# A change to a kernel

A Trainium2 kernel in raw Bass for eight cores. Each change is traced through the code before it is run; then its result is given, and at the end why.

## The inputs

From the reference program:

~~~python
D_MODEL = 1024
BATCH = 8
SEQ = 2048
DEPTH = 4
N_MIXERS = 3
N_A_LAYERS = (DEPTH + 2) // 3
N_B_LAYERS = (DEPTH + 1) // 3
N_C_LAYERS = DEPTH // 3
A_CHUNK = 128
A_GROUPS = 8
A_WIDTH = 3 * D_MODEL
A_GROUP_DIM = A_WIDTH // A_GROUPS
B_WIDTH = D_MODEL
B_WINDOWS = (2, 4, 8, 16)
B_GROUPS = len(B_WINDOWS)
B_GROUP_DIM = B_WIDTH // B_GROUPS
C_WIDTH = D_MODEL
C_KERNEL = 31
MLP_HIDDEN = 4 * D_MODEL
EPS = 1e-6
kernel_name = "interleaved_gmlp_pool_conformer_trunk"
def setup_inputs(seed: int = 0) -> dict:
    key = jax.random.key(seed)
    ks = iter(jax.random.split(key, 32))
    def nrm(shape, scale):
        return jax.random.normal(next(ks), shape, jnp.float32) * scale
    def gain(shape, noise=0.05):
        return 1.0 + nrm(shape, noise)
    na, nb, nc = N_A_LAYERS, N_B_LAYERS, N_C_LAYERS
    return {
        "x": nrm((BATCH, SEQ, D_MODEL), 1.0),
        "norm_mix": gain((DEPTH, D_MODEL)),
        "norm_mlp": gain((DEPTH, D_MODEL)),
        "norm_final": gain((D_MODEL,)),
        "a_w_in": nrm((na, D_MODEL, 2 * A_WIDTH), D_MODEL ** -0.5),
        "a_b_in": nrm((na, 2 * A_WIDTH), 0.01),
        "a_vn_g": gain((na, A_WIDTH)),
        "a_vn_b": nrm((na, A_WIDTH), 0.01),
        "a_w_s": nrm((na, A_GROUPS, A_CHUNK, A_CHUNK), A_CHUNK ** -0.5),
        "a_b_s": gain((na, A_GROUPS, A_CHUNK), 0.1),
        "a_w_out": nrm((na, A_WIDTH, D_MODEL), A_WIDTH ** -0.5),
        "b_w_in": nrm((nb, D_MODEL, B_WIDTH), D_MODEL ** -0.5),
        "b_w_grp": nrm((nb, B_GROUPS, B_GROUP_DIM, B_GROUP_DIM), B_GROUP_DIM ** -0.5),
        "b_b_grp": nrm((nb, B_GROUPS, B_GROUP_DIM), 0.01),
        "b_scale": gain((nb, B_WIDTH), 0.1),
        "b_w_out": nrm((nb, B_WIDTH, D_MODEL), B_WIDTH ** -0.5),
        "c_w_in": nrm((nc, D_MODEL, 2 * C_WIDTH), D_MODEL ** -0.5),
        "c_w_dw": nrm((nc, C_KERNEL, C_WIDTH), C_KERNEL ** -0.5),
        "c_b_dw": nrm((nc, C_WIDTH), 0.01),
        "c_ln_g": gain((nc, C_WIDTH)),
        "c_ln_b": nrm((nc, C_WIDTH), 0.01),
        "c_w_out": nrm((nc, C_WIDTH, D_MODEL), C_WIDTH ** -0.5),
        "m_w1": nrm((DEPTH, D_MODEL, MLP_HIDDEN), D_MODEL ** -0.5),
        "m_w2": nrm((DEPTH, MLP_HIDDEN, D_MODEL), MLP_HIDDEN ** -0.5),
    }
~~~

## The kernel

This version passes the check below. Parts that the changes do not touch are left out, as marked.

~~~python
import numpy as np
from contextlib import ExitStack
import concourse.bass as bass
import concourse.mybir as mybir
from concourse.bass_utils import run_bass_kernel_spmd
F32 = mybir.dt.float32
F32R = mybir.dt.float32r
BF16 = mybir.dt.bfloat16
AF = mybir.ActivationFunctionType
ALU = mybir.AluOpType
DSIZE = {F32: 4, F32R: 4, BF16: 2}
D = 1024
KC = 8
AW = 3072
ACJ = 24
HID = 4096
EPS = 1e-6
# ... lines 18 to 46 left out
def build_pvec(inp):
    pv = np.zeros((128, NPCOL), dtype=np.float32)
    def put(name, v):
        c = _cols(v)
        pv[:, PCOLS[name]:PCOLS[name] + c.shape[1]] = c
# ... lines 52 to 60 left out
    put("b_scale", inp["b_scale"][0])
    pv[:, PCOLS["c_mask"]:PCOLS["c_mask"] + 8] = np.arange(128)[:, None] % 8 == np.arange(8)[None, :]
# ... lines 63 to 68 stand in the diff
        self.lo, self.hi = lo, hi
        self.w = set()
        self.r = set()
        self.subs = []
        self.dead = False
        if lo is not None:
            keep = []
            for o in Res.live:
                if o.lo < hi and lo < o.hi:
                    self.r |= o.used()
                    o.kill()
                    if o.lo < lo:
                        keep.append(Res._rest(o, o.lo, lo))
                    if o.hi > hi:
                        keep.append(Res._rest(o, hi, o.hi))
                else:
                    keep.append(o)
            keep.append(self)
            Res.live = keep
    def used(self):
        u = self.w | self.r
        for x in self.subs:
            u |= x.used()
        return u
    def kill(self):
        self.dead = True
        for x in self.subs:
            x.kill()
    @staticmethod
    def _rest(o, lo, hi):
        n = Res()
        n.lo, n.hi, n.r, n.dead = lo, hi, o.used(), True
        return n
    def split(self, n):
# ... lines 103 to 109 stand in the diff
class Lazy:
    def __init__(self, bank, f):
        self.bank, self.f = bank, f
    def get(self):
        return self.f(self.bank.phys)
class Bank(Res):
    def __init__(self):
        super().__init__()
        self.refs = []
        self.phys = None
    def v(self, f=lambda t: t[:]):
        return Lazy(self, f)
def _r(a):
    return a.get() if isinstance(a, Lazy) else a
def I(_method, *args, **kwargs):
# ... lines 125 to 130 stand in the diff
class Sched:
    ENGS = ("pe", "act", "dve", "pool", "sp")
# ... lines 133 to 143 left out
    def op(self, eng, fns, rd=(), wr=(), cost=0.1, dma=None, nbytes=0, table=None, after=(), tag="", port=False):
# ... lines 145 to 147 left out
        o.i, o.eng, o.fns, o.cost, o.dma, o.nbytes, o.table, o.tag = len(self.ops), eng, fns, cost, dma, nbytes, table, tag
        o.port = port or (eng == "pool" and dma is None)
# ... lines 150 to 186 left out
        order = {e: [] for e in self.ENGS}
# ... lines 188 to 277 left out
        self.order = order
        self.total = max(o.end for o in ops)
    def emit(self, block, banks):
# ... lines 281 to 331 left out
        def play(eng):
            def body(e):
# ... lines 334 to 337 left out
                for lst, o in plan[eng]:
# ... lines 339 to 345 left out
                    o.fns[-1](e).then_inc(sems[o.pos], 1 if o.dma is None else 16)
# ... lines 347 to 359 left out
def c_pe(n, cols=512):
    return n * (cols * 0.4167 + 1.5) * 1e-3 if cols >= 256 else n * 0.06
# ... lines 362 to 375 stand in the diff
    NT = S // 512
    nc = bass.Bass("TRN2", target_bir_lowering=False)
    es = ExitStack()
    Res.live = []
    sc = Sched(nc, es)
    kinds = sorted(set(l % 3 for l in layers))
    dram = {}
    def din(name, shape):
        dram[name] = nc.dram_tensor(name, list(shape), F32, kind="ExternalInput").ap()
# ... lines 385 to 396 left out
    if 2 in kinds:
# ... lines 398 to 400 left out
        din("c_b_dw", (D,))
        din("c_w_out", (1, 2, 128, 4096))
# ... lines 403 to 409 stand in the diff
    used = {}
    def place(name, shape, dt, off, nres):
        used[name] = used.get(name, 0) + 1
# ... lines 413 to 416 left out
    def pers(name, shape, dt, nres=1):
        t, rs, size = place(name, shape, dt, cur[0], nres)
        cur[0] += (size + 31) // 32 * 32
        return t, rs
    X_OFF = cur[0]
    xT, x_r = pers("xT", (128, KC, S), F32, KC * NT)
    x_part = {}
    def xr(kc, tt, cs=slice(0, 512)):
        return x_part[(kc, tt, cs.start)] if cs.stop - cs.start < 512 else x_r[kc * NT + tt]
# ... lines 426 to 430 left out
    pv, (pv_res,) = pers("pv", (128, NPCOL), F32)
    onesr, (onesr_res,) = pers("onesr", (128, 128), F32R)
# ... lines 433 to 440 stand in the diff
        sqb.append((t, nc.alloc_sbuf_tensor_at(f"sqr{i}", [128, 512], F32R, offset=r.lo), r))
    sacc, (sacc_r,) = pers("sacc", (128, 512), F32)
    acc1, (acc1_r,) = pers("acc", (128, 512), F32R)
    rsb = [pers(f"rs{i}", (128, 512), F32) for i in range(2)]
    Z0 = cur[0]
    def zone(name, shape, dt, off, nres=1):
        return place(name, shape, dt, Z0 + off, nres)[:2]
    def xzone(name, shape, dt, off, nres=1):
# ... lines 449 to 452 left out
    last_load = [None]
    w_ops = []
    def take_slot():
        i = ring_n[0] % NSLOT
        ring_n[0] += 1
        return ring[i]
    def load_w(name, idx, blk, view, after=(), parts=1):
        a, b = view
        t, r, key = take_slot()
        n = a * b // parts
        rs = r.split(parts) if parts > 1 else [r]
        for i in range(parts):
            last_load[0] = sc.op("pool", I("dma_start", out=t[:, i * n:(i + 1) * n], in_=dram[name][idx, blk, :, i * n:(i + 1) * n],
                                           max_dma_last_dim=8192), wr=[rs[i]], cost=0.95,
                                 dma=key if i == 0 else sc.dma_key(f"{name}_{idx}_{blk}_{i}"), nbytes=512 * n, after=after[i] if parts > 1 and after else after, tag="load")
            w_ops.append(last_load[0])
        return t[:, 0:a * b].rearrange("p (a b) -> p a b", a=a), rs if parts > 1 else r
    def sp_dma(name, out, in_, rd=(), wr=(), nbytes=0, after=()):
        return sc.op("sp", I("dma_start", out=out, in_=in_), rd=rd, wr=wr, cost=0.06, dma=sc.dma_key(name),
                     nbytes=nbytes, after=after, tag=name)
    sp_dma("params", pv[:], dram["pvec"], wr=[pv_res], nbytes=128 * NPCOL * 4)
    first_x = []
    def load_x(tt, qs=range(4), after=()):
# ... lines 476 to 481 left out
        for tt in range(1, NT):
            load_x(tt)
    sc.op("dve", I("memset", onesf[:], 1.0), wr=[onesf_res])
    sc.op("dve", I("tensor_scalar", out=onesr[:], in0=onesf[:], scalar1=1.0 / D, scalar2=None, op0=ALU.mult),
          rd=[onesf_res], wr=[onesr_res])
# ... lines 487 to 509 stand in the diff
              rd=rd + [eps_res], wr=wr, cost=c_act(n), table="lnexp", tag="ln")
        sc.op("act", I("activation", out=out, in_=out, func=AF.Exp, scale=-0.5), wr=wr, cost=c_act(n), table="lnexp", tag="exp")
# ... lines 512 to 514 left out
    def warm(n, after=()):
        bk = Bank()
        sc.op("pe", [MM(bk.v(lambda t: t[:, 0:128]), sel[:], sel[:], True, True) for _ in range(n)], rd=[sel_res], wr=[bk], cost=c_pe(n, 128),
              after=after, tag="warm")
    def rms(tt, dst=None, mode="pool", cs=slice(0, 512), after=()):
# ... lines 520 to 523 left out
        bk = Bank()
# ... lines 525 to 550 left out
    def scale_x(kc, tt, gcol, out, wr, eng):
        if eng == "act":
            return sc.op("act", I("activation", out=out, in_=xs(kc, tt), func=AF.Copy, scale=pv[:, gcol + kc:gcol + kc + 1]),
                  rd=[xr(kc, tt), pv_res], wr=wr, cost=c_act(), tag="xg")
# ... lines 555 to 659 stand in the diff
            self.gcol = PCOLS[f"norm_mix{l}"]
            self.bucol, self.vgcol, self.vbcol = PCOLS[f"a_bu{ia}"], PCOLS[f"a_vng{ia}"], PCOLS[f"a_vnb{ia}"]
            self.h = [None] * NT
# ... lines 663 to 671 stand in the diff
            wmb, (wmb_r,) = self.wmb = zone("a_wmb", (128, 8, 128), BF16, SM_OFF + 12 * KB)
            ws, (ws_r,) = zone("a_ws", (128, 8, 128), F32, off)
# ... lines 674 to 680 left out
            for half in range(2):
# ... lines 682 to 684 left out
                for cj in range(half * 12, half * 12 + 12):
                    g = cj // 3
                    j = g - half * 4
# ... lines 688 to 700 stand in the diff
                xv_r = [Res(X_OFF + vp * 4 * S + 4096 + c * 1024, X_OFF + vp * 4 * S + 5120 + c * 1024) for c in range(4) for vp in range(6)]
            def vr(tt, c, vp):
# ... lines 703 to 866 left out
            for tt in range(NT):
                if not first or tt not in (pair or (0,)):
                    for vp in range(6):
# ... lines 870 to 877 stand in the diff
                USP(tt)
# ... lines 879 to 881 left out
                elif pair and tt == 1:
                    load_x(2, (3,), after=last_sp)
# ... lines 884 to 889 stand in the diff
        def __init__(self, l):
            self.gcol = PCOLS[f"norm_mix{l}"]
            self.h = [None] * NT
            self.rs = {}
# ... lines 894 to 914 stand in the diff
                sc.op("act", I("activation", out=wgs[:, k, :], in_=wg[:, k, :], func=AF.Copy, scale=pv[:, bscol + k:bscol + k + 1]),
                      rd=[wg_r, pv_res], wr=[wgs_r[k]], cost=c_act(256), tag="wgs")
# ... lines 917 to 932 left out
            for hh in range(2):
                w_, wr_ = wo[hh]
                for j in range(4):
                    dc = hh * 4 + j
                    sc.op("pe", [MM(bk.v(lambda t, dc=dc: t[:, 2 * dc:2 * dc + 2]), w_[:, ec, j * 128:(j + 1) * 128], bp[:, ec, :],
# ... lines 938 to 961 stand in the diff
                hT, hr = h[tt]
                for hh in range(2):
                    w_, wr_ = load_w("b_w_in", 0, hh, (8, 512))
# ... lines 965 to 981 left out
            def P(tt):
                for g in range(4):
# ... lines 984 to 986 left out
                    for c in range(2):
                        ini, ri = (0.0, []) if tt == 0 else (carry[:, g, c:c + 1], [ca_r[g]])
                        sc.op("dve", I("tensor_tensor_scan", out=src[:, c, :], data0=t[:, c, 16:W], data1=t[:, c, 16 - wn:W - wn],
                                       initial=ini, op0=ALU.add, op1=ALU.subtract), rd=[tr] + ri, wr=[sr[c]], cost=1.15, port=True,
                              tag="scan")
# ... lines 992 to 998 stand in the diff
                    if tt == 0:
# ... lines 1000 to 1006 left out
            def S2(tt):
                for dc in range(KC):
                    bk = Bank()
                    hh = dc // 4
                    for half in ((0, 1, 2, 3),):
                        order = [(g, kk) for g in half for kk in range(2)]
                        sc.op("pe", [MM(bk.v(), wf[:, 2 * g + kk, dc * 128:(dc + 1) * 128], pl[(tt, g)][0][:, kk, :],
                                        g == 0 and kk == 0, g == 3 and kk == 1) for g, kk in order],
                              rd=[wf_r[2 * (2 * g + kk) + hh] for g, kk in order] + [pl[(tt, g)][1][kk] for g, kk in order],
                              wr=[bk], cost=c_pe(8), tag="S2")
# ... lines 1017 to 1022 stand in the diff
                    if h[tt + 1] is None:
                        self.norm(tt + 1)
# ... lines 1025 to 1030 stand in the diff
    class MixC:
# ... lines 1032 to 1061 stand in the diff
            E += 128 + 1920
            mv, mv_r = zone("c_mv", (128, 16, 2), F32, E, 16)
# ... lines 1064 to 1090 left out
            def proj(Q, c0, nc_, s, w, wr_, yb, yr):
                bk = Bank()
# ... lines 1093 to 1107 stand in the diff
                    inv_sqrt(rr[:], crms_bk.v(lambda t: t[:, 0:32]), [crms_bk], [rr_r], 32)
                if Q == 0 and s < CRMS[-1]:
# ... lines 1110 to 1114 left out
            early = []
# ... lines 1116 to 1172 left out
            def ur(i, q):
                u_r = ub[i][1]
# ... lines 1175 to 1182 stand in the diff
            cms = {}
            built = {}
            def build(i, j):
                Q = stages[i][0]
                built[(i, j)] = taps(*units[i][j], *cms[Q], "dve" if j % 4 == 3 or i > 2 and j % 2 else "pool")
            for i, (Q, c0, nc_) in enumerate(stages):
                if c0 == 0:
                    w, wr_ = load_w("c_w_in", 0, Q, (8, 512))
# ... lines 1191 to 1230 left out
                bn(3, q)
# ... lines 1232 to 1238 stand in the diff
            for kc in range(3, KC):
                for tt in range(NT):
# ... lines 1241 to 1305 left out
            for qg in range(4):
# ... lines 1307 to 1311 left out
                for dc in range(0 if qg else 5, KC):
                    bk = Bank()
                    cwo(qg, dc, bk, 0, KC)
# ... lines 1315 to 1322 stand in the diff
    sc.dma_key("out")
    def store(tt, cs=slice(0, 512)):
        n = cs.stop - cs.start
        rs = None
        if final:
            rs = rms(tt, None, "pe" if n == 128 else "dve" if tt == NT - 2 else "pool", cs)
        parts = n < 512
# ... lines 1330 to 1334 left out
        def end():
            k = KC // 2 if n == 128 else 2
            for k0 in range(0, KC, k):
                rr = [xr(kc, tt, cs) for kc in range(k0, k0 + k)]
                x_ = xT[:, k0:k0 + k, tt * 512 + cs.start:tt * 512 + cs.stop]
                if final and parts:
                    sc.op("dve", I("tensor_tensor", out=x_, in0=x_, in1=rs[0].unsqueeze(1).broadcast_to([128, k, n]), op=ALU.mult),
                          rd=[rs[1]], wr=rr, cost=c_dve(k * n), port=True, tag="fin")
                elif final:
                    for kc in range(k0, k0 + k):
                        sc.op("dve", I("scalar_tensor_tensor", out=xs(kc, tt), in0=xs(kc, tt), scalar=pv[:, gain_f + kc:gain_f + kc + 1],
                                       in1=rs[0], op0=ALU.mult, op1=ALU.mult), rd=[rs[1], pv_res], wr=[xr(kc, tt)],
                              cost=c_dve(n), port=True, tag="fin")
                sc.op("sp", I("dma_start", out=out_d[tt, :, k0:k0 + k, cs], in_=x_), rd=rr, cost=0.06, dma="out", nbytes=128 * 4 * k * n,
                      tag="out")
        return end
    mixers = []
# ... lines 1352 to 1361 stand in the diff
    sc.schedule()
# ... lines 1363 to 1369 left out
def tiles(w, rows, cols):
    L, K, N = w.shape
    w = w.reshape(L, K // (128 * rows), rows, 128, N // cols, cols).transpose(0, 4, 1, 3, 2, 5)
    return w.reshape(L, -1, 128, rows * cols)
def in_maps_for(inp, x_shards, layers, final):
    f = lambda k: np.asarray(inp[k], dtype=np.float32)
    kinds = set(l % 3 for l in layers)
    shared = {"pvec": build_pvec(inp)}
# ... lines 1378 to 1387 left out
    if 2 in kinds:
# ... lines 1389 to 1392 left out
        for s in range(16):
            for j in range(3):
                for q in range(16):
                    lag = 16 * j + q - s
                    if 0 <= lag < CK:
                        taps[s, :, :, j, q] = wdw[CK - 1 - lag].reshape(128, 8).T
        shared["c_taps"] = taps.reshape(1, 128, 4, 32 * 48).transpose(0, 2, 1, 3)
# ... lines 1400 to 1407 stand in the diff
        m = dict(shared)
# ... lines 1409 to 1420 left out
~~~

## The check

Each version is built for the chip and then run in the instruction-level simulator with its race detector on. The run must end, and the outputs must be finite and agree with the reference within bounds. A version can fail by a data race, a semaphore race, a deadlock, NaN or inf, wrong values, a read of memory that it has not written, or a refusal by the build. The simulator fills memory that was never written with NaN and refuses most reads of bytes that still belong to an earlier tile.

## Change 1, to the kernel above

~~~diff
--- before.py
+++ after.py
@@ -63,6 +63,7 @@
     put("c_lng", inp["c_ln_g"][0])
     put("c_lnb", inp["c_ln_b"][0])
     return pv
+KORDER = (0, 4, 1, 5, 2, 6, 3, 7)
 class Res:
     live = []
     def __init__(self, lo=None, hi=None):
@@ -103,7 +104,7 @@
         l = []
         for _ in range(n):
             x = Res()
-            x.w, x.r = set(self.w), set(self.r)
+            x.w, x.r = set(self.w), self.used()
             l.append(x)
         self.subs += l
         return l
@@ -125,6 +126,8 @@
     return lambda e: getattr(e, _method)(*[_r(a) for a in args], **{k: _r(v) for k, v in kwargs.items()})
 def MM(out, lhsT, rhs, start, stop):
     return I("matmul", out, lhsT=lhsT, rhs=rhs, start=start, stop=stop)
+def MORE(out, lhsT, rhs, start, stop):
+    return I("matmul", out, lhsT=lhsT, rhs=rhs, start=start, stop=stop, skip_group_check=True)
 class Op:
     __slots__ = ("i", "eng", "fns", "deps", "cost", "dma", "nbytes", "banks", "table", "users", "left",
                  "ready", "start", "end", "pos", "val", "know", "tag", "port")
@@ -362,14 +365,14 @@
 def c_act(n=512):
     return 0.19 + n / 1250.0
 def c_dve(n=512, mode=1):
-    return 0.09 + n / (960.0 * mode)
+    return 0.155 + n / (960.0 * mode)
 def c_pool(n=512):
     return 0.2 + n / 400.0
 NSLOT = 5
 SLOT_ELEMS = 4096
 NSQ = 3
 KB = 1024
-HT_OFF = 54 * KB
+HT_OFF = 0
 SM_OFF = 70 * KB
 def build_program(S, layers, final):
     assert S % 512 == 0
@@ -403,7 +406,7 @@
         x_spill = nc.dram_tensor("x_spill", [NT, 128, 5, 512], F32, kind="Internal").ap()
     if layers:
         din("m_w1", (4, 8, 128, 4096))
-        din("m_w2", (4, 8, 128, 4096))
+        din("m_w2", (4, 16, 128, 2048))
     out_d = nc.dram_tensor("out", [NT, 128, KC, 512], F32, kind="ExternalOutput").ap()
     top = nc.sbuf_usable_end
     cur = [(nc.sbuf_base + 31) // 32 * 32]
@@ -433,8 +436,9 @@
     onesf, (onesf_res,) = pers("onesf", (128, 128), F32)
     ones1, (ones1_res,) = pers("ones1", (128, 128), F32R)
     sel, (sel_res,) = pers("sel", (128, 128), BF16)
-    epst, (eps_res,) = pers("epst", (128, 1), F32)
-    mhalf, (mh_res,) = pers("mhalf", (128, 4), F32)
+    small, (eps_res,) = pers("small", (128, 24), F32)
+    epst, mhalf, invc = small[:, 0:1], small[:, 4:8], small[:, 8:24]
+    mh_res, invc_r = Res(), Res()
     sqb = []
     for i in range(NSQ):
         t, (r,) = pers(f"sq{i}", (128, 512), F32)
@@ -487,23 +491,24 @@
     sc.op("dve", I("tensor_copy", out=ones1[:], in_=onesf[:]), rd=[onesf_res], wr=[ones1_res])
     sc.op("dve", I("memset", sel[:], 0.0), wr=[sel_res])
     sc.op("dve", I("memset", sel[0:1, :], 1.0), wr=[sel_res])
-    sc.op("dve", I("memset", epst[:], EPS), wr=[eps_res])
-    sc.op("pool", I("memset", mhalf[:], -0.5), wr=[mh_res])
+    sc.op("dve", I("memset", epst, EPS), wr=[eps_res])
+    sc.op("pool", I("memset", mhalf, -0.5), wr=[mh_res])
     rbn = [0]
     sqn = [0]
     def next_sq():
         sqn[0] += 1
         return sqb[sqn[0] % NSQ]
-    def sum_squares(tt, acc, acc_r, eng="pool", after=(), cs=slice(0, 512)):
+    def sum_squares(tt, acc, acc_r, eng="pool", after=(), cs=slice(0, 512), order=range(KC), run=None):
         n = cs.stop - cs.start
-        for kc in range(KC):
-            sq, sq_r = (sacc, sacc_r) if kc == 0 else next_sq()[::2]
+        run, run_r = run or (sacc, sacc_r)
+        for k, kc in enumerate(order):
+            sq, sq_r = (run, run_r) if k == 0 else next_sq()[::2]
             sc.op("act", I("activation", out=sq[:, cs], in_=xs(kc, tt)[:, cs], func=AF.Square),
                   rd=[xr(kc, tt, cs)], wr=[sq_r], cost=c_act(n), after=after, tag="sq")
-            if kc:
-                last = kc == KC - 1
-                sc.op(eng, I("tensor_tensor", out=acc[:, cs] if last else sacc[:, cs], in0=sacc[:, cs], in1=sq[:, cs], op=ALU.add),
-                      rd=[sq_r, sacc_r] if last else [sq_r], wr=[acc_r if last else sacc_r],
+            if k:
+                last = k == KC - 1
+                sc.op(eng, I("tensor_tensor", out=acc[:, cs] if last else run[:, cs], in0=run[:, cs], in1=sq[:, cs], op=ALU.add),
+                      rd=[sq_r, run_r] if last else [sq_r], wr=[acc_r if last else run_r],
                       cost=c_pool(n) if eng == "pool" else c_dve(n), port=True, tag="sqadd")
     def inv_sqrt(out, in_, rd, wr, n):
         sc.op("act", I("activation", out=out, in_=in_, func=AF.Ln, bias=epst[:, 0:1], scale=1.0),
@@ -555,105 +560,201 @@
         else:
             sc.op("dve", I("tensor_scalar", out=out, in0=xs(kc, tt), scalar1=pv[:, gcol + kc:gcol + kc + 1],
                            scalar2=None, op0=ALU.mult), rd=[xr(kc, tt), pv_res], wr=wr, cost=c_dve(512, 1.4), port=True, tag="xg")
-    def rmsnorm(tt, gcol, hT, hr, mode="pool", rs=None, after=()):
+    def rmsnorm_steps(tt, gcol, hT, hr, mode="pool", rs=None, after=(), order=range(KC)):
         rs, rs_r = rs or rms(tt, None, mode, after=after)
-        for kc in range(KC):
+        yield
+        for k, kc in enumerate(order):
             sc.op("dve", I("scalar_tensor_tensor", out=hT[:, kc, :], in0=xs(kc, tt),
                            scalar=pv[:, gcol + kc:gcol + kc + 1], in1=rs, op0=ALU.mult, op1=ALU.mult),
                   rd=[xr(kc, tt), rs_r, pv_res], wr=[hr[kc]], cost=c_dve(), port=True, tag="hT")
+            if k % 2:
+                yield
+    def run_all(steps):
+        for _ in steps or ():
+            pass
+    def rmsnorm(*args, **kwargs):
+        run_all(rmsnorm_steps(*args, **kwargs))
     def add_to_x(dc, tt, bk, cs=slice(0, 512)):
         sc.op("dve", I("tensor_tensor", out=xs(dc, tt)[:, cs], in0=bk.v(lambda t, cs=cs: t[:, cs]), in1=xs(dc, tt)[:, cs], op=ALU.add),
               rd=[bk], wr=[xr(dc, tt, cs)], cost=c_dve(cs.stop - cs.start), tag="xadd")
     def mix_h(i):
         return zone(f"hT{i}", (128, KC, 512), BF16, HT_OFF + 8 * KB * (i % 2), KC)
-    PLACES = {0: ((0, 8, 16, 30), (24, 26, 28, 38), (70, 74, 40), (78, 80, 82)),
-              1: ((54, 0, 8, 32), (50, 40, 42, 44), (46, 66), (52, 62, 64)),
-              2: ((0, 8, 16, 24), (46, 48, 50, 52), (32, 36, 62), (40, 42, 44))}
-    def mlp(l, after_tile, mode, last, setup):
+    H_BLK = 4
+    POOL_OFF = 32 * KB
+    POOL_N = 53
+    def c_fast(n=512):
+        return 0.09 + n / 1900.0
+    def mlp(l, nxt, last):
         gcol = PCOLS[f"norm_mlp{l}"]
-        p_h, p_rs, p_a, p_rl = PLACES[l % 3]
-        hT, aT, rl, rst, w = [], [], [], [], {}
-        def prep(tt):
-            hT.append(zone(f"mh{tt}", (128, KC, 512), BF16, p_h[tt] * KB, KC))
-            h, hr = hT[tt]
-            rst.append(zone(f"mrs{tt}", (128, 512), F32, p_rs[tt] * KB))
-            for kc in range(KC):
-                scale_x(kc, tt, gcol, h[:, kc, :], [hr[kc]], "dve" if kc % 2 else "act")
-            rms(tt, (rst[tt][0][:], rst[tt][1][0]), mode[tt])
-        def load(fb):
-            w[fb] = (load_w("m_w1", l, fb, (8, 512)),
-                     load_w("m_w2", l, fb, (4, 1024)))
-        def W1(fb, tt):
-            if fb == 0:
-                prep(tt)
-            if not aT:
-                rl.append(zone("rl0", (128, 512), F32, p_rl[0] * KB))
-                rl.extend(zone(f"rl{j}", (128, 512), F32, p_rl[j] * KB) for j in (1, 2))
-            if len(aT) <= an[0] < len(p_a):
-                aT.append(zone(f"aT{an[0]}", (128, 4, 512), BF16, p_a[an[0]] * KB, 4))
-            if fb not in w:
-                load(fb)
-            wa, wr_ = w[fb][0]
-            a, ar = act_of[(fb, tt)] = aT[an[0] % (3 if fb >= n_one else 2)]
-            an[0] += 1
-            h, hr = hT[tt]
-            for fc in range(4):
+        raw_first = l % 3 == 2
+        h, rst, A, w1 = {}, {}, {}, {}
+        first = [True]
+        pn = [22]
+        rsx_ = []
+        def tile():
+            off = POOL_OFF + pn[0] % POOL_N * KB
+            pn[0] += 1
+            t, (r,) = zone("m_t", (128, 512), BF16, off)
+            return t, r
+        def prep(tt, mode):
+            if raw_first and tt < 2:
+                h[tt] = mix_h4(tt)
+                hT, hr = h[tt]
+                for kc in range(KC):
+                    scale_x(kc, tt, gcol, hT[:, kc, :], [hr[kc]], "dve" if kc % 2 else "act")
+                rst[tt] = rms(tt, None, mode)
+                yield
+            else:
+                if tt == 2:
+                    rsx_.append(zone("m_rsx", (128, 512), F32, POOL_OFF + POOL_N * KB))
+                rs = rms(tt, (rsx_[0][0][:], rsx_[0][1][0]) if tt >= 2 else None, mode)
+                yield
+                h[tt] = mix_hall(tt) if l % 3 == 1 else mix_h4(tt)
+                yield from rmsnorm_steps(tt, gcol, *h[tt], rs=rs)
+        def G1(p, b, i):
+            if i % 2 == 0:
+                w1[(p, b, i // 2)] = load_w("m_w1", l, b * 2 + i // 2, (32, 128))
+            w, wr_ = w1[(p, b, i // 2)]
+            for n, t in ((0, 1), (1, 1), (0, 0), (1, 0)):
+                tt = 2 * p + t
+                hT, hr = h[tt]
                 bk = Bank()
-                for k0, k1 in ((0, 6), (6, 7), (7, 8)) if l % 3 == 2 and (fb, tt) == (0, 0) else ((0, 8),):
-                    w1_op[0] = sc.op("pe", [MM(bk.v(), wa[:, kc, fc * 128:(fc + 1) * 128], h[:, kc, :], kc == 0, kc == KC - 1)
-                                            for kc in range(k0, k1)], rd=[wr_] + hr[k0:k1], wr=[bk], cost=c_pe(k1 - k0), tag="W1")
-                r, (rr,) = rl[rn[0] % 3]
-                rn[0] += 1
-                sc.op("dve", I("scalar_tensor_tensor", out=r[:], in0=bk.v(), scalar=0.0, in1=rst[tt][0][:],
-                               op0=ALU.max, op1=ALU.mult), rd=[bk, rst[tt][1][0]], wr=[rr], cost=c_dve(), tag="relu")
-                sc.op("act", I("activation", out=a[:, fc, :], in_=r[:], func=AF.Square), rd=[rr], wr=[ar[fc]],
-                      cost=c_act(), tag="sqr")
-        def W2(fbs, tt, parts=((0, 512),)):
-            for p0, p1 in parts:
-                cs = slice(p0, p1)
-                for dc in range(KC):
-                    bk = Bank()
-                    for j, fb in enumerate(fbs):
-                        wb, wr_ = w[fb][1]
-                        a, ar = act_of[(fb, tt)]
-                        sc.op("pe", [MM(bk.v(lambda t, cs=cs: t[:, cs]), wb[:, fc, dc * 128:(dc + 1) * 128], a[:, fc, cs],
-                                        j == 0 and fc == 0, j == len(fbs) - 1 and fc == 3) for fc in range(4)],
-                              rd=[wr_] + ar, wr=[bk], cost=c_pe(4, p1 - p0), tag="W2")
-                    add_to_x(dc, tt, bk, cs)
-                while ends:
-                    ends.pop()()
-                if 7 in fbs:
-                    end = after_tile(tt, cs) if len(parts) > 1 else after_tile(tt)
-                    if end:
-                        ends.append(end)
-        an, rn, act_of, ends, w1_op = [0], [0], {}, [], [None]
-        n_one = 8 if l % 3 == 1 else 6
-        one = [(fb, tt) for fb in range(n_one) for tt in range(NT)]
-        W1(0, 0)
-        for i, (fb, tt) in enumerate(one):
-            if i + 1 < len(one):
-                W1(*one[i + 1])
-            elif n_one < 8:
-                an[0] = 2
-                W1(6, 0)
-            W2((fb,), tt)
-            if setup and (fb, tt) == (2, 0):
-                setup(HT_OFF, [w1_op[0]])
-        if n_one < 8:
-            load(7)
-            for tt in range(NT):
-                W1(7, tt)
-                if tt + 1 < NT:
-                    W1(6, tt + 1)
-                if last and tt == NT - 1:
-                    cuts = ((0, 256), (256, 384), (384, 512))
+                for k0, k1 in ((0, 6), (6, 7), (7, 8)) if raw_first and first[0] else ((0, KC),):
+                    sc.op("pe", [MM(bk.v(), w[:, (i % 2 * 2 + n) * KC + kc, :], hT[:, kc, :], kc == 0, kc == KC - 1)
+                                 for kc in range(k0, k1)], rd=[wr_] + hr[k0:k1], wr=[bk], cost=c_pe(k1 - k0), tag="W1")
+                if tt in rst:
+                    sc.op("dve", I("scalar_tensor_tensor", out=bk.v(), in0=bk.v(), scalar=0.0, in1=rst[tt][0],
+                                   op0=ALU.max, op1=ALU.mult), rd=[rst[tt][1]], wr=[bk], cost=c_dve(), tag="relu")
+                else:
+                    sc.op("act", I("activation", out=bk.v(), in_=bk.v(), func=AF.Relu), wr=[bk], cost=c_act(), tag="relu")
+                a, ar = A[(p, b, i, "A%d%d" % (t + 1, n + 1))] = tile()
+                sc.op("act", I("activation", out=a[:], in_=bk.v(), func=AF.Square), rd=[bk], wr=[ar], cost=c_act(), tag="sqr")
+            first[0] = False
+        def comb(out, o_r, x, x_r, y, y_r, op):
+            sc.op("dve", I("tensor_tensor", out=out, in0=x, in1=y, op=op), rd=[r for r in (x_r, y_r) if r is not o_r], wr=[o_r],
+                  cost=c_fast(), port=True, tag="comb")
+        def sums(p, b, i):
+            def get(k):
+                return A[(p, b, i, k)]
+            def put(k, x, y, op, to=None):
+                t, r = A[(p, b, i, k)] = to or tile()
+                comb(t[:], r, get(x)[0][:], get(x)[1], get(y)[0][:], get(y)[1], op)
+            put("S1", "A21", "A22", ALU.subtract)
+            put("m2", "A11", "S1", ALU.subtract)
+            put("m3", "A21", "A11", ALU.subtract, get("A21"))
+            put("n4", "A12", "m2", ALU.subtract)
+        def load2(b, d, plain=False):
+            t, r, key = take_slot()
+            last_load[0] = sc.op("pool", I("dma_start", out=t[:, 0:2048], in_=dram["m_w2"][l, b * 4 + d], max_dma_last_dim=8192), wr=[r],
+                                 cost=0.95, dma=key, nbytes=512 * 2048, tag="load")
+            w_ops.append(last_load[0])
+            v = {k: t[:, j * 512:(j + 1) * 512] for j, k in enumerate(("W11", "W12", "W21", "W22", "T1", "n2", "T4"))}
+            vr = dict(zip(v, r.split(7)))
+            if not plain:
+                comb(v["T1"], vr["T1"], v["W12"], vr["W12"], v["W11"], vr["W11"], ALU.subtract)
+                comb(v["W12"], vr["W12"], v["W22"], vr["W22"], v["W12"], vr["W12"], ALU.add)
+                comb(v["n2"], vr["n2"], v["W22"], vr["W22"], v["T1"], vr["T1"], ALU.add)
+                comb(v["T4"], vr["T4"], v["W21"], vr["W21"], v["n2"], vr["n2"], ALU.subtract)
+            return {k: v[k].rearrange("p (i c) -> p i c", i=4) for k in v}, vr
+        def G2(p, b, d):
+            w, wr_ = load2(b, d)
+            x11, x12, x21, x22 = ((d, 2 * p), (d + 4, 2 * p), (d, 2 * p + 1), (d + 4, 2 * p + 1))
+            a, f, e, g = Bank(), Bank(), Bank(), Bank()
+            def prod(bk, ak, wk, start, outs):
+                mm = MM if start else MORE
+                ts = [A[(p, b, i, ak)] for i in range(H_BLK)]
+                sc.op("pe", [mm(bk.v(), w[wk][:, i, :], ts[i][0][:], start and i == 0, i == H_BLK - 1) for i in range(H_BLK)],
+                      rd=[wr_[wk]] + [r for _, r in ts], wr=[bk], cost=c_pe(4), tag="W2")
+                for dc, tt in outs:
+                    add_to_x(dc, tt, bk)
+            prod(a, "A11", "W11", True, [x11])
+            prod(f, "A12", "W21", True, [x11])
+            prod(e, "m3", "W12", True, [x22])
+            prod(a, "m2", "n2", False, [x21])
+            prod(g, "n4", "W22", True, [x12])
+            prod(e, "A22", "T4", False, [x21])
+            prod(a, "S1", "T1", False, [x12, x22])
+        def plain_block(p, b):
+            ws = [load2(b, d, True) for d in range(4)]
+            for t in range(2):
+                tt = 2 * p + t
+                parts = ((0, 512),)
+                if t:
+                    parts = ((0, 256), (256, 384), (384, 512))
                     for dc in range(KC):
                         rs = xr(dc, tt).split(3)
-                        x_part.update(((dc, tt, c[0]), r) for c, r in zip(cuts, rs))
-                    W2((6, 7), tt, cuts)
-                    ends.pop()()
-                else:
-                    W2((6, 7), tt)
+                        x_part.update(((dc, tt, c[0]), r) for c, r in zip(parts, rs))
+                for p0, p1 in parts:
+                    cs = slice(p0, p1)
+                    for dc in range(KC):
+                        bk = Bank()
+                        w, wr_ = ws[dc % 4]
+                        for n in range(2):
+                            wk = f"W{n + 1}{dc // 4 + 1}"
+                            ts = [A[(p, b, i, "A%d%d" % (t + 1, n + 1))] for i in range(H_BLK)]
+                            sc.op("pe", [MM(bk.v(lambda v, cs=cs: v[:, cs]), w[wk][:, i, :], ts[i][0][:, cs], n == 0 and i == 0,
+                                            n == 1 and i == H_BLK - 1) for i in range(H_BLK)],
+                                  rd=[wr_[wk]] + [r for _, r in ts], wr=[bk], cost=c_pe(4, p1 - p0), tag="W2")
+                        add_to_x(dc, tt, bk, cs)
+                    while ends:
+                        ends.pop()()
+                    ends.append(nxt(tt, cs) if t else nxt(tt))
+            ends.pop()()
+        ends = []
+        work = []
+        def step(n=1):
+            for _ in range(n):
+                if work and next(work[0], work) is work:
+                    work.pop(0)
+        def gen_store(tt):
+            end = nxt(tt)
+            yield
+            end()
+        early = [prep(tt, "pool") for tt in range(2)]
+        yield early
+        for e in early:
+            run_all(e)
+        pipe = [(p, b) for p in range(2) for b in range(4)]
+        for i in range(H_BLK):
+            G1(0, 0, i)
+            sums(0, 0, i)
+        for j, (p, b) in enumerate(pipe):
+            more = j + 1 < len(pipe)
+            if (p, b) == (0, 0):
+                work.extend(prep(tt, "pool") for tt in (2, 3))
+            if (p, b) == (1, 0):
+                work.extend(gen_store(tt) if last else nxt.after_steps(tt) for tt in (0, 1))
+            if (p, b) == (1, 3) and not last:
+                work.extend(iter(nxt.late_steps(tt)) for tt in (0, 1))
+            while (p, b) == (0, 3) and work:
+                step()
+            for i in range(H_BLK):
+                plain = last and not more
+                if more and i < H_BLK - 1:
+                    G1(*pipe[j + 1], i)
+                if not plain:
+                    G2(p, b, i)
+                elif i == 0:
+                    while work:
+                        step()
+                    plain_block(p, b)
+                if more:
+                    if i == H_BLK - 1:
+                        G1(*pipe[j + 1], i)
+                    if not (last and j + 2 == len(pipe)):
+                        sums(*pipe[j + 1], i)
+                step()
+        while work:
+            step()
+        if not last and nxt:
+            for tt in (2, 3):
+                run_all(nxt.after_steps(tt))
+                run_all(nxt.late_steps(tt))
+    def mix_h4(tt):
+        return zone(f"mh{tt}", (128, KC, 512), BF16, 8 * KB * tt, KC)
+    hall = nc.alloc_sbuf_tensor_at("hall", [128, KC, S], BF16, offset=Z0)
+    def mix_hall(tt):
+        return hall[:, :, tt * 512:(tt + 1) * 512], [Res(Z0 + kc * 2 * S + tt * 1024, Z0 + kc * 2 * S + tt * 1024 + 1024) for kc in range(KC)]
     class MixA:
         def __init__(self, l, ia):
             self.ia = ia
@@ -663,9 +764,12 @@
         def norm(self, tt, after=(), mode="pool"):
             self.h[tt] = mix_h(tt)
             rmsnorm(tt, self.gcol, *self.h[tt], mode=mode, after=after)
-        def after_tile(self, tt):
+        def after_steps(self, tt):
             if tt == 0:
-                self.norm(tt)
+                self.h[tt] = mix_h(tt)
+                yield from rmsnorm_steps(tt, self.gcol, *self.h[tt])
+        def late_steps(self, tt):
+            return ()
         def setup(self, off, after=()):
             ia = self.ia
             Sm, S_r = self.S = zone("a_S", (128, ACJ, 128), F32, SM_OFF, ACJ)
@@ -688,13 +792,13 @@
                     sc.op("dve", I("scalar_tensor_tensor", out=Sm[:, cj, :], in0=bk.v(lambda t, j=j: t[:, j * 128:(j + 1) * 128]),
                                    scalar=pv[:, self.vbcol + cj:self.vbcol + cj + 1], in1=bs[:, g, :], op0=ALU.mult, op1=ALU.add),
                           rd=[bk, bs_r, pv_res], wr=[S_r[cj]], cost=c_dve(128), tag="S")
-        def body(self, first):
+        def body(self, first, early):
             ia, h = self.ia, self.h
-            v, v_r = zone("a_v", (128, 4, AW), BF16, 0, 24)
-            bvb, bv_r = zone("a_bvb", (128, AW), BF16, 24 * KB, 6)
+            v, v_r = zone("a_v", (128, 4, AW), BF16, 22 * KB, 24)
+            bvb, bv_r = zone("a_bvb", (128, AW), BF16, 16 * KB, 6)
             st, st_r = zone("a_st", (128, 2, 4, 6, 6), F32, SM_OFF + 14 * KB, 48)
             sm, sm_r = zone("a_sm", (128, 2, 4, 4), F32, SM_OFF + 14 * KB + 1152, 8)
-            UOFF = 30 * KB
+            UOFF = 46 * KB
             pair = (0, 1) if first and NT >= 4 else ()
             if pair:
                 xb = xT[:].bitcast(BF16)
@@ -870,8 +974,7 @@
                         V(tt, vp, load_v(vp))
                     ST(tt)
                 if tt == 0:
-                    if first:
-                        self.setup(UOFF, after=third[:1])
+                    self.setup(UOFF, after=third[:1])
                     uT, u_r = zone("a_uT", (128, ACJ, 512), BF16, UOFF, ACJ)
                 if pair and tt == 0:
                     ST(1)
@@ -884,6 +987,9 @@
                     mid = lambda after: self.norm(2, after=after, mode="dve")
                 elif tt + 1 < NT:
                     self.norm(tt + 1, after=[late_u[0]])
+                else:
+                    for e in early:
+                        run_all(e)
                 WO(tt, mid)
     class MixB:
         W = 528
@@ -894,21 +1000,26 @@
         def norm(self, tt):
             self.h[tt] = mix_h(tt)
             rmsnorm(tt, self.gcol, *self.h[tt], rs=self.rs.get(tt))
-        def after_tile(self, tt):
+        def after_steps(self, tt):
             if tt < 2:
-                self.norm(tt)
+                self.h[tt] = mix_h(tt)
+                yield from rmsnorm_steps(tt, self.gcol, *self.h[tt])
             else:
-                t, (r,) = zone(f"b_rs{tt}", (128, 512), F32, (50 + 2 * (tt - 2)) * KB)
+                t, (r,) = zone(f"b_rs{tt}", (128, 512), F32, (66 + 2 * (tt - 2)) * KB)
                 self.rs[tt] = rms(tt, (t[:], r), "pool" if tt == 2 else "dve")
+                yield
+        def late_steps(self, tt):
+            return ()
         def setup(self, off):
             bgcol, bscol = PCOLS["b_bgrp"], PCOLS["b_scale"]
             self.wf = zone("b_wf", (128, KC, 1024), BF16, SM_OFF, KC * 2)
             self.cb = zone("b_cb", (128, KC), F32, SM_OFF + 16 * KB)
             wf, wf_r = self.wf
             cb, (cb_r,) = self.cb
-            wgs, wgs_r = zone("b_wgs", (128, KC, 256), BF16, off, KC)
-            bp, (bp_r,) = zone("b_bp", (128, KC, 2), BF16, off + 4 * KB)
-            bf, (bf_r,) = zone("b_bf", (128, 3, KC), F32, off + 4 * KB + 32)
+            wgs, wgs_r, _ = take_slot()
+            wgs, wgs_r = wgs[:, 0:2048].rearrange("p (k c) -> p k c", k=KC), wgs_r.split(KC)
+            bp, (bp_r,) = zone("b_bp", (128, KC, 2), BF16, off)
+            bf, (bf_r,) = zone("b_bf", (128, 3, KC), F32, off + 32)
             wg, wg_r = load_w("b_w_grpT", 0, 0, (8, 256))
             wo = [load_w("b_w_out", 0, hh, (8, 512)) for hh in range(2)]
             for k in range(KC):
@@ -938,24 +1049,22 @@
                                     ec == 0, ec == KC - 1) for ec in range(KC)], rd=[wr_, bp_r], wr=[bk], cost=c_pe(8, 128), tag="cb")
             sc.op("dve", I("tensor_reduce", out=cb[:], in_=bk.v(lambda t: t[:, 0:16].rearrange("p (a b) -> p a b", b=2)),
                            axis=mybir.AxisListType.X, op=ALU.add), rd=[bk], wr=[cb_r], tag="cb")
-        def body(self, first):
+        def body(self, first, early):
             W = self.W
             h = self.h
             if first:
                 for tt in range(NT):
-                    self.after_tile(tt)
-            self.setup(45 * KB)
-            wf, wf_r = self.wf
-            cb, (cb_r,) = self.cb
+                    run_all(self.after_steps(tt))
             NP = 6
-            pext = [zone(f"b_px{i}", (128, 2, W), F32, 2 * W * 4 * i) for i in range(NP)]
-            o = 2 * W * 4 * NP
+            pext = [zone(f"b_px{i}", (128, 2, W), F32, 16 * KB + 2 * W * 4 * i) for i in range(NP)]
+            o = 16 * KB + 2 * W * 4 * NP
             win = [zone(f"b_w{i}", (128, 2, 512), F32, o + 4 * KB * i, 2) for i in range(3)]
             o += 12 * KB
-            pool_ = [zone(f"b_pl{i}", (128, 2, 512), BF16, o + 2 * KB * i, 2) for i in range(4)]
+            pool_ = [zone(f"b_pl{i}", (128, 2, 512), BF16, o + 2 * KB * i, 2) for i in range(6)]
+            o += 4 * KB
             fix = zone("b_fx", (128, 2, 16), F32, o + 8 * KB)
             carry, ca_r = zone("b_ca", (128, 4, 2), F32, o + 8 * KB + 128, 4)
-            assert o + 8 * KB + 160 <= 45 * KB
+            assert o + 8 * KB + 160 <= 65 * KB + 256
             pw = {}
             pl = {}
             def S1(tt):
@@ -992,7 +1101,7 @@
                     if tt + 1 < NT:
                         sc.op("act", I("activation", out=carry[:, g, :], in_=src[:, :, 511], func=AF.Copy), rd=sr, wr=[ca_r[g]],
                               cost=0.2, tag="carry")
-                    po, po_r = pool_[g]
+                    po, po_r = pool_[(tt * 4 + g) % 6]
                     pl[(tt, g)] = (po, po_r)
                     sc.op("dve", I("scalar_tensor_tensor", out=po[:], in0=src[:], scalar=1.0 / wn, in1=t[:, :, 16:W],
                                    op0=ALU.mult, op1=ALU.subtract), rd=sr + [tr], wr=po_r, cost=c_dve(1024), port=True, tag="pooled")
@@ -1017,6 +1126,9 @@
                     sc.op("dve", I("scalar_tensor_tensor", out=xs(dc, tt), in0=bk.v(), scalar=cb[:, dc:dc + 1], in1=xs(dc, tt),
                                    op0=ALU.add, op1=ALU.add), rd=[bk, cb_r], wr=[xr(dc, tt)], cost=c_dve(), tag="xadd")
             S1(0)
+            self.setup(65 * KB + 256)
+            wf, wf_r = self.wf
+            cb, (cb_r,) = self.cb
             P(0)
             for tt in range(NT):
                 if tt + 1 < NT:
@@ -1025,6 +1137,11 @@
                     S1(tt + 1)
                     if tt + 2 < NT and h[tt + 2] is None:
                         self.norm(tt + 2)
+                if tt in (1, 2):
+                    next(early[tt - 1])
+                elif tt == 3:
+                    for e in early:
+                        run_all(e)
                 S2(tt)
                 if tt + 1 < NT:
                     P(tt + 1)
@@ -1032,30 +1149,31 @@
         def __init__(self, l):
             self.gcol = PCOLS[f"norm_mix{l}"]
             self.started = False
+            self.hr = [[None] * NT for kc in range(KC)]
         def start(self):
             self.started = True
-            hh = [zone(f"c_h{i}", (128, 4, S), BF16, o * KB, 4) for i, o in enumerate((70, 16))]
-            self.h = [hh[kc // 4][0][:, kc % 4, :] for kc in range(KC)]
-            self.hr = [hh[kc // 4][1][kc % 4].split(NT) for kc in range(KC)]
-            _, r, _ = take_slot()
-            self.acc = nc.alloc_sbuf_tensor_at("c_acc", [128, S], F32R, offset=r.lo)
-            self.acc_r = r.split(NT)
-        def after_tile(self, tt):
+            self.acc, self.acc_r = zone("c_acc", (128, S), F32R, 78 * KB, NT)
+        def after_steps(self, tt):
+            h, hr = mix_hall(tt)
+            for j, kc in enumerate(KORDER):
+                self.hr[kc][tt] = hr[kc]
+                scale_x(kc, tt, self.gcol, h[:, kc, :], [hr[kc]], "act")
+                if tt < 2 and j % 2:
+                    yield
+            sp_dma(f"spill{tt}", x_spill[tt], xT[:, 3:8, tt * 512:(tt + 1) * 512], rd=[xr(kc, tt) for kc in range(3, 8)],
+                   nbytes=128 * 5 * 2048)
+            yield
+        def late_steps(self, tt):
             if not self.started:
                 self.start()
-            h = self.h
-            xg = [scale_x(kc, tt, self.gcol, h[kc][:, tt * 512:(tt + 1) * 512], [self.hr[kc][tt]], "act") for kc in range(KC)]
-            if tt < NT - 1:
-                sum_squares(tt, self.acc[:, tt * 512:(tt + 1) * 512], self.acc_r[tt])
-            else:
-                sum_squares(tt, self.acc[:, tt * 512:(tt + 1) * 512], self.acc_r[tt], "dve", after=[xg[5]])
-            sp_dma(f"spill{tt}", x_spill[tt], xT[:, 3:8, tt * 512:(tt + 1) * 512], rd=[xr(kc, tt) for kc in range(3, 8)],
-                   nbytes=128 * 5 * 2048)
-        def body(self, first):
+            sum_squares(tt, self.acc[:, tt * 512:(tt + 1) * 512], self.acc_r[tt], "dve" if tt == NT - 1 else "pool", order=KORDER,
+                        run=(rsb[0][0], rsb[0][1][0]) if tt == NT - 1 else None)
+            yield
+        def body(self, first, early):
             if first:
                 for tt in range(NT):
-                    self.after_tile(tt)
-            h = [t.rearrange("p (n s) -> p s n", s=16) for t in self.h]
+                    run_all(self.after_steps(tt))
+            h = hall[:].rearrange("p k (n s) -> p k s n", s=16)
             E = 48 * KB
             rr, (rr_r,) = zone("c_r", (128, 32), F32, E)
             st, st_r = zone("c_st", (128, 16, 5, 6), F32, E + 128, 16)
@@ -1093,15 +1211,16 @@
                 norms = Q == 0 and s in CRMS
                 cut = ((0, 6), (6, 7), (7, 8)) if Q == 0 and s < 7 and not norms else ((0, 8),)
                 for k0, k1 in cut:
-                    fns = [MM(bk.v(lambda t: t[:, 0:2 * nc_]), h[kc][:, s, :],
-                              w[:, kc, :].rearrange("p (a c) -> p a c", a=2)[:, :, c0:c0 + nc_], kc == 0, kc == KC - 1)
-                           for kc in range(k0, k1)]
-                    rd, wr = [wr_] + [x for kc in range(k0, k1) for x in self.hr[kc]], [bk]
+                    fns = [MM(bk.v(lambda t: t[:, 0:2 * nc_]), h[:, kc, s, :],
+                              w[:, kc, :].rearrange("p (a c) -> p a c", a=2)[:, :, c0:c0 + nc_], kc == KORDER[0], kc == KORDER[-1])
+                           for kc in KORDER[k0:k1]]
+                    rd, wr = [wr_] + [x for kc in KORDER[k0:k1] for x in self.hr[kc]], [bk]
                     if norms:
                         n = CRMS.index(s) * 8
                         fns = [f for ab in zip(crms_fns[n:n + 8], fns) for f in ab]
                         rd, wr = rd + self.acc_r + [onesr_res], [bk, crms_bk]
-                    last_pe[0] = sc.op("pe", fns, rd=rd, wr=wr, cost=c_pe(k1 - k0, 2 * nc_) + 0.8 * norms, tag="cproj")
+                    last_pe[0] = sc.op("pe", fns, rd=rd, wr=wr, cost=c_pe(k1 - k0, 2 * nc_) + 0.8 * norms, after=crms if Q or s > 6 else (),
+                                       tag="cproj")
                     if norms:
                         crms.append(last_pe[0])
                 if norms and s == CRMS[-1]:
@@ -1175,8 +1294,8 @@
                 return u_r[q >= 4::2] if i == len(stages) - 1 else u_r
             def bn(i, q):
                 sc.op("dve", I("bn_stats", out=st[:, q, i, :], in_=ub[i][0][:, q, :]), rd=ur(i, q), wr=[st_r[q]], cost=c_dve(stages[i][2]), tag="cbn")
-            y[0] = zone("c_y0", (128, 32, 16, 8), BF16, 0, 4)
-            U_OFF = (0, 32, 54, 16)
+            y[0] = zone("c_y0", (128, 32, 16, 8), BF16, 70 * KB, 4)
+            U_OFF = (32, 54, 70, 0)
             stages = [(0, 0, 256), (1, 0, 256), (2, 0, 256), (3, 0, 192), (3, 192, 64)]
             units = [[(k, b) for k in range(c0 // 64, (c0 + nc_) // 64) for b in range(2)] for Q, c0, nc_ in stages]
             yt = yt_r = None
@@ -1232,7 +1351,7 @@
             warm(16, [last_pe[0]])
             u, (u_r,) = zone("c_u3b", (128, 16, 64), F32, U_OFF[3] * KB, 1)
             ub.append((u, u_r.split(4)))
-            zb = [zone(f"c_z{i}", (128, 4, 1024), BF16, (70 + 8 * i) * KB, 16) for i in range(2)]
+            zb = [zone(f"c_z{i}", (128, 4, 1024), BF16, (16 + 8 * i) * KB, 16) for i in range(2)]
             for j in range(2):
                 conv(4, *units[4][j], built[(4, j)], yt, yt_r)
             warm(48, [last_pe[0]])
@@ -1315,8 +1434,6 @@
                     cadd(qg, dc, bk)
             for b in norm_bufs:
                 b.r |= lent.used()
-    invc, (invc_r,) = pers("invc", (128, 16), F32)
-    Z0 = cur[0]
     for j in range(16):
         sc.op("pool", I("memset", invc[:, j:j + 1], 1.0 / (j + 1)), wr=[invc_r])
     gain_f = PCOLS["norm_final"]
@@ -1352,10 +1469,10 @@
     for l in layers:
         mixers.append(MixA(l, l // 3) if l % 3 == 0 else MixB(l) if l % 3 == 1 else MixC(l))
     for li, l in enumerate(layers):
-        mixers[li].body(li == 0)
         nxt = mixers[li + 1] if li + 1 < len(layers) else None
-        modes = {0: ("pool",) * 4, 1: ("dve", "dve", "dve", "pool"), 2: ("dve", "pool", "pool", "pool")}
-        mlp(l, nxt.after_tile if nxt else store, modes[l % 3], nxt is None, nxt.setup if isinstance(nxt, MixA) else None)
+        chan = mlp(l, nxt or store, nxt is None)
+        mixers[li].body(li == 0, next(chan))
+        run_all(chan)
     if not layers:
         for tt in range(NT):
             store(tt)()
@@ -1400,8 +1517,10 @@
         shared["c_b_dw"] = f("c_b_dw")[0]
         shared["c_w_out"] = tiles(f("c_w_out"), 8, 512)
     if layers:
-        shared["m_w1"] = tiles(f("m_w1"), 8, 512)
-        shared["m_w2"] = tiles(f("m_w2"), 4, 1024)
+        w1 = f("m_w1").reshape(-1, KC, 128, 4, 2, 2, 2, 128).transpose(0, 3, 5, 2, 6, 4, 1, 7)
+        shared["m_w1"] = w1.reshape(-1, 8, 128, 4096)
+        w2 = f("m_w2").reshape(-1, 4, 2, 4, 128, 2, 4, 128).transpose(0, 1, 6, 4, 2, 5, 3, 7)
+        shared["m_w2"] = w2.reshape(-1, 16, 128, 2048)
     shared = {k: np.ascontiguousarray(v) for k, v in shared.items()}
     maps = []
     for x in x_shards:
~~~

### Trace

1. Hunks in order.
   - `KORDER` is added. `split` seeds children from `self.used()`. `MORE` is a matmul with `skip_group_check=True`.
   - `HT_OFF` goes from 54 KB to 0. `m_w2` becomes (4,16,128,2048).
   - `small` packs `epst`, `mhalf` and `invc`. `sum_squares` gains `order` and `run`.
   - `mlp` becomes a generator: 2x2 block products with seven multiplications, 1 KB tiles `m_t` in 53 slots from 32 KB, `m_rsx` at 85 KB, and `hall` at Z0.
   - MixA moves `a_v`, `a_bvb` and `UOFF`, and always calls `setup` in the body. MixB moves its zones, has 6 pool buffers, and puts `wgs` in a ring slot.
   - MixC reads `hall`, puts `c_acc` at 78 KB, and changes `U_OFF`, `c_y0` and `c_z`. The driver and the host layouts change.

2. Are the `small` columns disjoint? They are 0, 4:8 and 8:24, each written by its own memset. `mh_res` and `invc_r` are plain `Res()` objects, so no zone kills them. The size is 96 bytes, against 32+32+64 before.

3. Host layout of `m_w1`. The hidden index splits as b, n, i//2, i%2, c. The transpose gives block b*2+i//2 and inner index (i%2*2+n)*8+kc, which is exactly `w[:, (i % 2 * 2 + n) * KC + kc, :]`. For `m_w2` the block is b*4+d and the inner order is (n, half, i, c), so W11, W12, W21, W22 are runs of 512. Both agree.

4. Algebra. The weights become T1=W12-W11, W12'=W22+W12, n2=W22+T1 and T4=W21-n2. T1 is formed before W12 is overwritten. The activations give S1=A21-A22, m2=A11-S1, m3=A21-A11 (over A21, after S1) and n4=A12-m2.
   - a = A11·W11, then +m2·n2, then +S1·T1; e = m3·W12', then +A22·T4.
   - x21 = A11W11+m2n2+m3W12'+A22T4. Here m2n2 = (A11-A21+A22)(W22+W12-W11) and m3W12' = (A21-A11)(W22+W12). Their sum with A11W11 is A22(W22+W12-W11)+A21W11. Adding A22(W21-W22-W12+W11) leaves A21W11+A22W21. Correct.
   - x22 = a+m3W12' = A22·n2+A21W11+(A21-A22)(W12-W11) = A21W12+A22W22. Correct.
   - x12 = A11W11+m2n2+S1T1+n4W22. Since m2=A11-S1, this is A11W11+A11n2-S1n2+S1T1+(A12-A11+S1)W22. With n2-T1=W22 it is A11(W11+n2-W22)+A12W22 = A11W12+A12W22. Correct.
   - x11 = A11W11+A12W21, read from a and f.

5. PSUM continuation. Does the second product into `a` add? The first matmul has start=True. The Trainium skill's PSUM page says that a matmul without `first_mm` adds where the bit is set, that VectorE accesses do not change the bits, and that a synchronised read mid-group is allowed. The read is `rd=[bk]` and the next product is `wr=[bk]`, which follows that read. Each `Bank` is one physical bank while in use, so no other clear reaches it. The relu in place writes fp32 through `bk.v()`, with one PSUM tensor input. Legal.

6. Tile slots. Each i takes 4 tiles in `G1` and 3 in `sums`, 28 per block. Before `G2(p,b,3)` the next block has taken 21, so 28+21=49 ≤ 53. `G1(...,3)` comes after that `G2` and may overwrite older tiles. In the last layer's plain block `sums` is skipped, and A11 to A22 are untouched. Closed.

7. `c_acc` at 78..86 KB covers slots 46..52 and is created in `late_steps` during block (1,3). Block 7 has pn 218..245, slots 6..33. Block 6 (190..217) used slots 31..52 and 0..5, and its last `G2` is issued before (1,3). `m_rsx` was last read in `prep(3)`, drained by `while (p, b) == (0, 3) and work`. No live tile is killed.

8. Norm buffers. In layer kind 2, `rst[0]` and `rst[1]` live in `rsb` through p=0; tiles 2 and 3 use `m_rsx`, and `work` runs them one after the other. The next user of `rsb` comes at (1,0), after the last p=0 `G1`. In MixB `next(early[0])` runs before S2(1) and reads x tile 0, complete after S2(0). Closed.

9. `hall`. Intervals start at Z0+kc*4096+tt*1024, length 1024, and match the slice for tile tt. MixB drains `early` at tt=3; this kills `pext` (from 16 KB) and `mix_h`, but of the zones S2(3) reads only `wf`, `cb` and `pl`. `pl` lies at 54016..66304, above 32 KB. MixC's `after_steps(0)` replaces only stripes whose `G1` reads were issued in p=0.

10. MixB zones: 16384+25344+12288=54016; six buffers end at 66304; `fix` and `carry` end at 66464. `setup` uses 66816..66944, and `b_rs2` starts at 67584. The slot rotation (tt*4+g)%6 overwrites after S2(tt) in program order.

11. Does `wgs` in an unloaded slot miss older users? `split` now copies `self.used()`, which includes earlier children. The later load writes `r`, whose `used()` includes the new ones. `load2` splits into 7x512=3584 ≤ 4096 elements. Plain blocks hold four of five slots, with no other load. The op body that consumes these sets is left out.

12. MixA: `h` 0..16, `bvb` 16..22, `v` 22..46, `uT` 46..70, S 70..82, wmb 82..84, st from 84 KB. Adjacent, none overlapping. `early` runs before WO(3) and touches 0..16 KB. `third` in a non-first MixA is defined in omitted lines, so it is not judged.

13. MixC: `KORDER` sets start at its first element and stop at its last, with cuts over the same order. `hall` viewed as p k s n gives the same 128 columns as before. U3 at 0 and `c_z` at 16..32 KB lie over `hall`; `c_y0` 70..78 and `c_acc` 78..86 KB are disjoint. Whether omitted zones occupy 32..48 or 54..70 KB when u0 and u1 are made cannot be seen.

14. Space. The highest zone end moves from 86 KB+32 to 87 KB (`m_rsx`). Known persistents: 65536 (xT) + 40960 (ring) + 1536+256 (ones, sel) + 96 + 6144 (sq) + 4096 (sacc, acc) + 4096 (rsb) = 122720. Adding 89088 gives 211808, against about 208 KB = 212992. That leaves 1184 bytes for `pv` and the base. The visible column names suggest about 256 to 264 columns, 1024 to 1056 bytes. It fits narrowly if the base is small, but `NPCOL` and the base are not printed.

15. Can bank allocation lock? `a` waits for g's add on x12, so it holds a bank until `g` gets one. A G2 needs four banks of eight; whether the scheduler runs far ahead is in omitted lines.

16. Precision. Sums are stored in bf16, and each product accumulates in fp32. The signs pair non-negative squares by subtraction, which keeps operands small. The error grows modestly, and the bound is not printed.

17. Weighing. No printed line gives a certain fault. The riskiest new access is the resumed accumulation in bank `a` after a VectorE read, closed by `wr=[bk]` on each `prod` and start=False. The remaining risks include the narrow space total, the hidden MixC zones and the bf16 error. The forecast is that the version passes.

Verdict before the run: it passes the check (chance of passing: 77 in 100).

### Result

The version passed the check. It also gave the right result on a Trainium2 chip.

## Why change 1 passed

A near version read memory that it had not written, or went out of bounds:

~~~text
RuntimeError: Attempt to read data for sbuf tensor mh3_179 (id: 142) accessed memory that's potentially conflicting with
  - a_v_66 (line 418, 
~~~

From that version to this one (the hunks that bear on the fault; 5 others are left out):

~~~diff
--- before.py
+++ after.py
@@ -725,4 +725,8 @@
             if (p, b) == (1, 0):
                 work.extend(gen_store(tt) if last else nxt.after_steps(tt) for tt in (0, 1))
+            if (p, b) == (1, 3) and not last:
+                work.extend(iter(nxt.late_steps(tt)) for tt in (0, 1))
+            while (p, b) == (0, 3) and work:
+                step()
             for i in range(H_BLK):
                 plain = last and not more
~~~

The easiest place to break is the first read of tile 3's normalised input. `work.extend(prep(tt, "pool") for tt in (2, 3))` is advanced by one `step()` per `i`, four per block. Each of these generators takes seven steps: the `rms` yield, the first yield of `rmsnorm_steps`, four yields for pairs of `kc`, and the pop. Two need 14, but only 12 have run when block (0, 3) starts. Tile 3 is then at its fifth step, with `kc` 0 to 5 written.

At `i` = 0 of that block, `G1(*pipe[j + 1], i)` is `G1(1, 0, 0)`. It reads all eight `kc` of `mh2` and `mh3`. The line `while (p, b) == (0, 3) and work:` runs the remaining steps first.

The near version lacks it. There `kc` 6 and 7 of `mh3`, at 30 to 32 KB, still belong to `a_v`, which spans 22 to 46 KB. The message names exactly that pair, `mh3_179` and `a_v_66`. That the read is the `G1` matmul of the first layer's MLP is likely; the message does not name the instruction. The rule, that most reads of bytes still owned by an earlier tile are refused, comes from the stated check and the message. A dependency list cannot order a read after a write issued later in the program.

The trace in hindsight. Step 7 came nearest: it quotes `while (p, b) == (0, 3) and work`, but only to free `m_rsx`. It never counts the 14 generator steps against the 12 available, nor asks whether `mh3` is complete before `G1(1, 0, 0)`. Step 17 ranks the resumed accumulation in bank `a` as riskiest, so the real risk was not closed. Step 2 is wrong in one detail: columns 8:24 (`invc`) are written by sixteen one-column memsets, not by one, which changes nothing in its conclusion. 

The pass settles the space total of step 14, the hidden MixC zones of step 13, the bank holding of step 15 and the bf16 error of step 16 for this check. Steps 11 to 15 lean on left-out lines; the column count in step 14 is a guess.

To carry over. When a change spreads a producer over a generator advanced a fixed number of times per block, count its yields plus the final pop against the advances made before the first consumer is issued.
